# Decoder layer: differential attention, gated linear attention and a gated feed-forward block

A Trainium2 kernel in Tile, and a series of changes to it. Each change is traced through the code, then its result is given.

The kernel projects eight 128-token row blocks through column blocks of `w_proj`. Each operand of the projections and of the feed-forward products is split into a high and a low F32R part, and `mm3` forms these products from three accumulating matmuls. While the projections run, `order.tick` lets the `Order` object emit queued tasks of the `DiffHead` and `GlaPair` objects between matmuls; each task runs as one whole call. The feed-forward part forms seven block products per matrix product with shared PSUM accumulators (`X`, `Y` and `Z` in the gate and up products), and passes activations through `act_d` in DRAM. Tagged tiles rotate through a fixed number of slots: PSUM has four tags of two banks each, and a slot is refilled after the earlier tile's last access. Semaphores are generated from the tile accesses, and some stretches fix the order on the named engines with `manual_schedule`.

## The inputs

The reference program's inputs, by name, type and shape:

~~~text
x: float32 [1, 1024, 1024]
attn_norm_gain: float32 [1, 1024]
w_in: float32 [1, 1024, 3088]
q_norm_gain: float32 [1, 64]
k_norm_gain: float32 [1, 64]
lambda_q1: float32 [1, 64]
lambda_k1: float32 [1, 64]
lambda_q2: float32 [1, 64]
lambda_k2: float32 [1, 64]
diff_out_norm_gain: float32 [1, 128]
w_gla_gate_up: float32 [1, 16, 256]
b_gla_gate: float32 [1, 256]
gla_out_norm_gain: float32 [1, 128]
w_out: float32 [1, 1024, 1024]
ffn_norm_gain: float32 [1, 1024]
w_ffn_gate: float32 [1, 1024, 2816]
w_ffn_up: float32 [1, 1024, 2816]
w_ffn_down: float32 [1, 2816, 1024]
~~~

## The kernel

This version passes the check below. Parts that the changes do not touch are left out, as marked.

~~~python
import math
from contextlib import ExitStack
import concourse.bass as bass
import concourse.tile as tile
from concourse import mybir
from concourse.masks import make_identity, make_lower_triangular, make_upper_triangular
from concourse._compat import with_exitstack
F32 = mybir.dt.float32
F32R = mybir.dt.float32r
I32 = mybir.dt.int32
AF = mybir.ActivationFunctionType
ALU = mybir.AluOpType
AX = mybir.AxisListType
PSUM = bass.MemoryType.PSUM
DRAM = bass.MemoryType.DRAM
P = 128
T = 1024
D = 1024
NT = T // P
ND = D // P
DFF = 2816
NJ = DFF // P
EPS = 1e-6
LAMBDA_INIT = 0.8 - 0.6 * math.exp(-0.0)
NEG = -1.0e30
NLEV = 7
PACE = 0.8
CAP = 2.0
SLACK = 1.1
FIRST = 5
EDGE = 24
CONSTANTS_AT = 1
POOL = {mybir.EngineType.Pool}
COMPUTE = {mybir.EngineType.PE, mybir.EngineType.Activation, mybir.EngineType.DVE, mybir.EngineType.Pool}
ELEMENTWISE = {mybir.EngineType.Pool, mybir.EngineType.DVE, mybir.EngineType.Activation}
BLOCKS = [("D", 0), ("B", 0), ("A", 0), ("D", 1), ("B", 1), ("A", 1), ("D", 2), ("D", 3)]
def _block_cols(kind, i):
    if kind == "D":
        c = [(128 * i, 128), (512 + 128 * i, 128), (1024 + 128 * i, 128)]
        if i == 0:
            c.append((3072, 16))
        return c
    if kind == "A":
        return [(1536 + 128 * i, 128), (1792 + 128 * i, 128), (2048 + 256 * i, 128)]
    return [(2048 + 256 * i + 128, 128), (2560 + 256 * i, 256)]
BLOCK_COLS = [_block_cols(*b) for b in BLOCKS]
NIN = len(BLOCKS)
OUT_COLS = [(0, 384), (384, 384), (768, 256)]
BLOCK_N = [sum(n for _, n in c) for c in BLOCK_COLS] + [n for _, n in OUT_COLS]
BLOCK_OFF = [ND * sum(BLOCK_N[:i]) for i in range(len(BLOCK_N))]
HEAD_ORDER = [4, 5, 6, 7, 0, 1, 2, 3]
class Task:
    def __init__(self, fn, cost=0.0, preds=(), banks=None, rings=None, work=(0.0, 0.0)):
        self.fn, self.cost, self.preds, self.work = fn, cost, list(preds), work
        self.banks, self.rings = banks or {}, rings or {}
        self.end = None
class Order:
    RINGS = {"e": 4, "wT": 3}
    def __init__(self):
        self.now, self.credit, self.tasks = 0.0, 0.0, []
        self.free = {k: [0.0, 0.0] for k in ("s", "tr", "ms")}
        self.held = {k: [] for k in self.RINGS}
        self.busy = [0.0, 0.0]
    def load(self, *work):
        self.busy = [max(b, self.now) + w for b, w in zip(self.busy, work)]
        return max(self.busy)
    def take(self, ring, releaser=None):
        self.held[ring].append(releaser)
# ... lines 69 to 84 left out
    def run(self, t):
        self.tasks.remove(t)
        self.now = max(self.now, self.ready(t)) + t.cost
        for tag, (n, hold) in t.banks.items():
            f = self.free[tag] = sorted(self.free[tag])
            f[:n] = [self.now + hold] * n
        t.end = self.now
        t.done = self.load(*t.work) if max(t.work) > 0 else t.end
        t.fn()
    def step(self):
        for t in self.tasks:
            at = self.ready(t)
            if at is not None and at <= self.now:
                self.run(t)
                return t
        return None
    def tick(self, cost):
        self.now += cost
        self.credit = min(self.credit + PACE * cost, CAP)
        while self.credit > 0:
            t = self.step()
            if t is None:
                break
            self.credit -= t.cost
    def force(self, until=None):
        while self.tasks if until is None else until.end is None:
            if self.step() is None:
                at = [(r, i) for i, r in enumerate(self.ready(t) for t in self.tasks) if r is not None]
                self.run(self.tasks[min(at)[1]])
@with_exitstack
def decoder_layer(ctx: ExitStack, tc, xt, vecs, lams, w_proj, w_up, w_gu, w_dn, out):
    nc = tc.nc
    def pool(name, bufs=1, side="left", **k):
        return tc.tile_pool(name=name, bufs=bufs, side=side, reuse_waits="tile", **k)
# ... lines 119 to 123 left out
    psum = ctx.enter_context(tc.tile_pool(name="psum", bufs=2, space=PSUM))
    dram = ctx.enter_context(tc.tile_pool(name="dram", bufs=1, space=DRAM))
    ACT_SET = "natural_log_exp_and_others"
    nc.scalar.preload_act_table_set(ACT_SET)
    ident = const.tile([P, P], F32, name="ident")
    make_identity(nc, ident)
    ident8 = const.tile([P, P], F32, name="ident8")
    tri_incl = const.tile([P, P], F32, name="tri_incl")
    tri_strict = const.tile([P, P], F32, name="tri_strict")
    masks = const.tile([P, NLEV, 64], F32, name="masks")
    ndist = keep.tile([P, T], F32, name="ndist")
    vec = const.tile([P, 24], F32, name="vec")
    ones = const.tile([P, P], F32, name="ones")
    rsx = const.tile([P, NT], F32, name="rsx")
    nlam = const.tile([P, 1], F32, name="nlam")
    wu = const.tile([17, 256], F32, name="wu")
    glrT = const.tile([32, T], F32, name="glrT")
    slopes = [2.0 ** (-8.0 * (h + 1.0) / 4.0) for h in range(4)]
    def make_constants(tmp):
        lam4 = tmp.tile([P, 4, 64], F32, name="lam4")
        nc.vector.tensor_scalar_mul(ident8, ident, 0.125)
        make_upper_triangular(nc, tri_incl, val=1.0 / 16.0, diag=True)
        make_lower_triangular(nc, tri_strict, val=1.0 / 16.0, diag=False)
        nc.gpsimd.iota(ndist, pattern=[[1, T]], base=-(T - P), channel_multiplier=-1,
                       allow_small_or_imprecise_dtypes=True)
        nc.gpsimd.affine_select(out=ndist, in_=ndist, compare_op=ALU.is_ge, fill=NEG, base=T - P,
                                pattern=[[-1, T]], channel_multiplier=1)
        nc.gpsimd.memset(glrT, 1.0)
        nc.sync.dma_start(vec[:, 0:4], vecs[:, 0:4])
        nc.sync.dma_start(lam4, lams.rearrange("p (f d) -> p f d", d=64))
        nc.sync.dma_start(wu, w_up)
        for h in range(4):
            nc.vector.tensor_scalar_mul(vec[:, 4 + h : 5 + h], vec[:, 0:1], 0.125 / slopes[h])
        nc.vector.tensor_scalar_mul(vec[:, 2:3], vec[:, 2:3], 1.0 - LAMBDA_INIT)
        lp = tmp.tile([P, 2, 64], F32, name="lp")
        l2 = small.tile([P, 2], F32, name="l2", bufs=1)
        nc.vector.tensor_mul(lp, lam4[:, 0:4:2, :], lam4[:, 1:4:2, :])
        nc.vector.reduce_sum(l2, lp, axis=AX.X)
        nc.scalar.activation(l2, l2, AF.Exp)
        nc.vector.tensor_sub(nlam, l2[:, 1:2], l2[:, 0:1])
        nc.vector.tensor_scalar_add(nlam, nlam, -LAMBDA_INIT)
    def make_masks():
        nc.gpsimd.memset(masks, 1.0)
        for lv in range(NLEV):
            c = 1 << lv
            n = 64 // c
            mv = masks[:, lv, :].rearrange("p (n c) -> p n c", c=c)
            nc.gpsimd.affine_select(out=mv, in_=mv, compare_op=ALU.is_ge, fill=0.0, base=0,
                                    pattern=[[-2 * c, n], [0, c]], channel_multiplier=1)
            nc.gpsimd.affine_select(out=mv, in_=mv, compare_op=ALU.is_ge, fill=0.0, base=c - 1,
                                    pattern=[[2 * c, n], [0, c]], channel_multiplier=-1)
    def rstd(ss, n, width, name):
        a = small.tile([P, n], F32, name=f"{name}_a", tag=f"rs_a{n}")
        y = small.tile([P, n], F32, name=f"{name}_y", tag=f"rs_y{n}")
        u = small.tile([P, n], F32, name=f"{name}_u", tag=f"rs_u{n}")
        nc.vector.tensor_scalar(a, ss, 1.0 / width, EPS, ALU.mult, ALU.add)
        nc.scalar.activation(y, a, AF.Ln)
        nc.scalar.activation(y, y, AF.Exp, scale=-0.5)
        nc.vector.scalar_tensor_tensor(u, y, -0.5, y, ALU.mult, ALU.mult)
        nc.vector.tensor_mul(u, u, a)
        nc.vector.scalar_tensor_tensor(y, u, 1.5, y, ALU.add, ALU.mult)
        return y
    def split(raw, hi, lo):
        nc.scalar.copy(hi, raw)
        nc.vector.tensor_sub(lo, raw, hi.bitcast(F32))
    def split_scaled(src, gain, hi, lo):
        nc.scalar.activation(hi, src, AF.Copy, scale=gain)
        nc.vector.scalar_tensor_tensor(lo, src, gain, hi.bitcast(F32), ALU.mult, ALU.subtract)
    def mm3(ps, ah, al, bh, bl, first, last, **k):
        nc.tensor.matmul(ps, ah, bh, start=first, stop=False, **k)
        nc.tensor.matmul(ps, ah, bl, start=False, stop=False, **k)
        nc.tensor.matmul(ps, al, bh, start=False, stop=last, **k)
    def new_nt(half, what):
        h = ntp.tile([P, ND, 512], F32R, name=f"{what}h{half}", tag=f"nh{half}")
        l = ntp.tile([P, ND, 512], F32R, name=f"{what}l{half}", tag=f"nl{half}")
        return h, l
    def columns(t):
        return slice(P * (t % 4), P * (t % 4) + P)
    mixed_d = [[dram.tile([P, 512], F32, name=f"mixed{hf}_{c}") for c in range(ND)] for hf in range(2)]
    wctx, actx = ExitStack(), ExitStack()
    ctx.enter_context(pool("edge", 1, "right")).tile([P, EDGE], F32, name="edge")
# ... lines 205 to 212 left out
    def load_unit(b, d):
        split_unit(b, d, fetch_unit(b, d))
    def fetch_unit(b, d, first=None):
        n = BLOCK_N[b]
        if first is None:
            raw = wp.tile([P, n], F32, name=f"wr{b}_{d}", tag="wr", bufs=3)
        else:
            raw = first.tile([P, n], F32, name=f"wr{b}_{d}")
        o = BLOCK_OFF[b] + d * n
        nc.sync.dma_start(raw, w_proj[:, o : o + n])
        return raw
    def split_unit(b, d, raw):
        n = BLOCK_N[b]
        order.load(0.5, 0.5)
        h = wp.tile([P, n], F32R, name=f"wh{b}_{d}", tag="wh", bufs=9)
        l = wp.tile([P, n], F32R, name=f"wl{b}_{d}", tag="wl", bufs=9)
        if b < NIN:
            split_scaled(raw, vec[:, 8 + d : 9 + d], h, l)
        else:
            split(raw, h, l)
        wunits[b, d] = (h, l)
    def project(b, t, evac, first=None):
        n = BLOCK_N[b]
        ps = psum.tile([P, 512], F32, name=f"pp{b}_{t}", tag="s" if b == 0 and t in (2, 3) else "mm")
        nh, nl = nT[t // 4]
        sl = slice(P * (t % 4), P * (t % 4) + P)
        for d in range(ND):
            mm3(ps[:, :n], nh[:, d, sl], nl[:, d, sl], *wunits[b, d], d == 0, d == ND - 1)
            order.tick(3 * n / 2400)
        if first is not None:
            first(t, ps)
        if t % 4 == 0:
            make_room(BLOCKS[b][0])
        evac(t, ps)
        order.load(0.3, 0.4)
    def emit_mixed(hf, c, om):
        pt = psum.tile([P, 512], F32, name=f"pmx{hf}_{c}", tag="tr")
        for i in range(4):
            nc.tensor.transpose(pt[:, P * i : P * i + P], om[:, i, :], ident)
        if mixT[hf] is not None:
            g = vec[:, 2:3] if c < 4 else vec[:, 3:4]
            split_scaled(pt, g, mixT[hf][0][:, c, :], mixT[hf][1][:, c, :])
        else:
            order.take("wT")
            mt = dp.tile([P, 512], F32, name=f"mt{hf}_{c}", tag="wT", bufs=3)
            nc.scalar.copy(mt, pt)
            nc.sync.dma_start(mixed_d[hf][c], mt)
            spilled[hf].append(c)
    class DiffHead:
        def __init__(self, h):
            self.h = h
            self.stg, self.v, self.qk, self.gl = [None, None], [None, None], {}, {}
            self.w, self.wT, self.oss, self.r = {}, {}, {}, {}
        def evac(self, t, ps):
            h, hf, i = self.h, t // 4, t % 4
            if i == 0:
                self.stg[hf] = sp.tile([P, 4, 256], F32, name=f"stg{h}_{hf}", tag="stg", bufs=3)
                self.v[hf] = dp.tile([P, 4, P], F32, name=f"v{h}_{hf}", tag="v", bufs=3)
            rs = rsx[:, t : t + 1]
            nc.scalar.mul(self.stg[hf][:, i, :], ps[:, 0:256], rs)
            nc.vector.tensor_scalar_mul(self.v[hf][:, i, :], ps[:, 256:384], rs)
            if h == 0:
                if i == 0:
                    self.gl[hf] = small.tile([P, 4, 16], F32, name=f"gl{hf}", tag="gl", bufs=2)
                nc.vector.tensor_scalar_mul(self.gl[hf][:, i, :], ps[:, 384:400], rs)
        def low_rank(self, hf, gl):
            pg = psum.tile([P, 512], F32, name=f"pg{hf}", tag="tr")
            for i in range(4):
                nc.tensor.transpose(pg[0:16, P * i : P * i + P], gl[:, i, :], ident)
            nc.vector.tensor_copy(glrT[0:16, 512 * hf : 512 * hf + 512], pg[0:16, :])
        def normed(self, hf):
            h, s = self.h, self.stg[hf]
            order.take("e")
            sq = ep.tile([P, 4, 256], F32, name=f"dsq{h}_{hf}", tag="e")
            nc.scalar.activation(sq, s, AF.Square)
            ss = small.tile([P, 16], F32, name=f"dss{h}_{hf}", tag="ss16")
            nc.vector.reduce_sum(ss, sq.rearrange("p a (g d) -> p (a g) d", d=64), axis=AX.X)
            rs = rstd(ss, 16, 64, f"d{h}_{hf}")
            sv = s.rearrange("p a (g d) -> p (a g) d", d=64)
            nc.vector.tensor_mul(sv, sv, rs.unsqueeze(2).to_broadcast([P, 16, 64]))
        def turned(self, hf):
            h, s = self.h, self.stg[hf]
            for j, (nm, gc) in enumerate((("q", 4 + h), ("k", 1))):
                pt = psum.tile([P, 512], F32, name=f"p{nm}{h}_{hf}", tag="tr")
                for i in range(4):
                    nc.tensor.transpose(pt[:, P * i : P * i + P], s[:, i, P * j : P * j + P], ident)
                hi = dp.tile([P, 512], F32R, name=f"{nm}h{h}_{hf}", tag=f"{nm}h{hf}", bufs=1)
                lo = dp.tile([P, 512], F32R, name=f"{nm}l{h}_{hf}", tag=f"{nm}l{hf}", bufs=1)
                split_scaled(pt, vec[:, gc : gc + 1], hi, lo)
                self.qk[nm, hf] = (hi, lo)
            self.oss[hf] = small.tile([P, 4], F32, name=f"oss{h}_{hf}", tag="oss")
            self.r[hf] = small.tile([P, 4, 2], F32, name=f"r{h}_{hf}", tag="r")
        def scores(self, i, ch, user):
# ... lines 306 to 310 left out
            if ch == 0:
                self.nm = small.tile([P, 2, 2], F32, name=f"nm{h}_{i}", tag="nm")
                order.take("e", user)
                order.take("e")
                self.e = [ep.tile([P, T], F32, name=f"e{h}_{i}_{m}", tag="e") for m in range(2)]
            nm, e = self.nm, self.e
            n = min(512, cols - 512 * ch)
            ps = [psum.tile([P, 512], F32, name=f"s{h}_{i}_{m}_{ch}", tag="s") for m in range(2)]
# ... lines 319 to 331 left out
            l = small.tile([P, 2], F32, name=f"l{h}_{i}", tag="l")
# ... lines 333 to 337 left out
            cf = small.tile([P, 1], F32, name=f"cf{h}_{i}", tag="cf")
# ... lines 339 to 341 left out
        def weights(self, i, user):
            h, w = self.h, self.w.pop(i)
            for g in range((i + 4) // 4):
                n = min(4, i + 1 - 4 * g)
                pt = psum.tile([P, 512], F32, name=f"pw{h}_{i}_{g}", tag="tr")
# ... lines 347 to 350 left out
                wT = dp.tile([P, 512], F32, name=f"wT{h}_{i}_{g}", tag="wT", bufs=3)
                nc.scalar.copy(wT[:, : P * n], pt[:, : P * n])
                self.wT[i, g] = wT
        def outputs(self, i):
            h, iq = self.h, i % 4
            if iq == 0:
                self.om = dp.tile([P, 4, P], F32, name=f"om{h}_{i // 4}", tag="om", bufs=1)
            po = psum.tile([P, 512], F32, name=f"po{h}_{i}", tag="ms")
# ... lines 359 to 363 left out
            jk = ep.tile([P, P], F32, name=f"jk{h}_{i}", tag="jk", bufs=1)
            nc.scalar.activation(jk, po[:, 0:P], AF.Square, accum_out=self.oss[i // 4][:, iq : iq + 1])
            if iq == 3:
                hf, om = i // 4, self.om
                r0 = self.r[hf][:, :, 0]
                r2 = small.tile([P, 4], F32, name=f"r2{h}_{hf}", tag="r2")
# ... lines 370 to 374 left out
        def tasks(self, hf):
            h = self.h
            add = order.tasks.append
            N = Task(lambda: self.normed(hf), rings={"e": 1}, work=(2.8, 1.3))
            Q = Task(lambda: self.turned(hf), 0.86, [(N, 5.5 * SLACK)], {"tr": (2, 1.8)}, work=(1.3, 1.2))
# ... lines 380 to 386 left out
            for i in range(4 * hf, 4 * hf + 4):
                cols = P * (i + 1)
                nch = (cols + 511) // 512
                O = Task(lambda i=i: self.outputs(i), 0.213 * (i + 1), (), {"ms": (1, 0.7)},
                         work=(1.2 if i % 4 == 3 else 0.0, 0.4))
                W = Task(lambda i=i, O=O: self.weights(i, O), 0.107 * (i + 1), (), {"tr": (nch, 0.9)}, {"wT": nch},
                         work=(0.0, 0.1 * nch + 0.0008 * cols))
                for ch in range(nch):
                    n = min(512, cols - 512 * ch)
                    S = Task(lambda i=i, ch=ch, W=W: self.scores(i, ch, W), n / 400, [prev_s],
# ... lines 397 to 410 left out
            X = Task(lambda: emit_mixed(hf, h, self.om), 0.43, [(O, 4.0 * SLACK)], {"tr": (1, 0.9)}, {"wT": 1},
# ... lines 412 to 418 left out
    class GlaPair:
        def __init__(self, p):
            self.p = p
            self.stg, self.v, self.g, self.at = {}, {}, {}, {}
            self.S, self.XQ, self.g4 = None, {}, {}
        def evac_b(self, t, ps):
            p, hf, i = self.p, t // 4, t % 4
            if i == 0:
                self.g[hf] = gp.tile([P, 4, 256], F32, name=f"go{p}_{hf}", tag="go", bufs=2)
                self.v[hf] = gp.tile([P, 4, 256], F32, name=f"gv{p}_{hf}", tag="gv", bufs=2)
            rs = rsx[:, t : t + 1]
            nc.scalar.mul(self.g[hf][:, i, :], ps[:, 128:384], rs)
            nc.vector.tensor_scalar_mul(self.v[hf][:, i, P : 2 * P], ps[:, 0:128], rs)
        def evac_a(self, t, ps):
            p, hf, i = self.p, t // 4, t % 4
            if i == 0:
                self.stg[hf] = sp.tile([P, 4, 256], F32, name=f"gstg{p}_{hf}", tag="stg", bufs=3)
            rs = rsx[:, t : t + 1]
            nc.scalar.mul(self.stg[hf][:, i, :], ps[:, 0:256], rs)
            nc.vector.tensor_scalar_mul(self.v[hf][:, i, 0:P], ps[:, 256:384], rs)
        def silu(self, hf):
            g = self.g[hf]
            order.take("e")
            e = ep.tile([P, 4, 256], F32, name=f"gs{self.p}_{hf}", tag="e")
            nc.scalar.activation(e, g, AF.Abs)
            nc.scalar.activation(e, e, AF.Exp, scale=-1.0)
            nc.scalar.activation(e, e, AF.Ln, bias=1.0)
            e2, g2 = (a.rearrange("p a k -> p (a k)") for a in (e, g))
            nc.vector.scalar_tensor_tensor(e2, g2, 0.0, e2, ALU.min, ALU.subtract)
            nc.scalar.activation(e, e, AF.Exp)
            nc.gpsimd.tensor_mul(g, g, e)
        def gates(self, hf, user):
            p = self.p
            pz = psum.tile([P, 512], F32, name=f"pz{p}_{hf}", tag="ms")
# ... lines 453 to 457 left out
            g = ep.tile([P, 512], F32, name=f"ge{p}_{hf}", tag="e")
# ... lines 459 to 463 left out
        def turned(self, hf):
            p, s = self.p, self.stg[hf]
            pq = psum.tile([P, 512], F32, name=f"pgq{p}_{hf}", tag="tr")
            pk = psum.tile([P, 512], F32, name=f"pgk{p}_{hf}", tag="tr")
# ... lines 468 to 472 left out
            self.kT = gp.tile([P, 512], F32, name=f"gkT{p}_{hf}", tag="gkT", bufs=1)
# ... lines 474 to 477 left out
        def prepare(self, hf):
            p, s, g4 = self.p, self.stg[hf], self.g4[hf]
            pb = psum.tile([P, 512], F32, name=f"pb{p}_{hf}", tag="ms")
            pf = psum.tile([P, 512], F32, name=f"pf{p}_{hf}", tag="ms")
# ... lines 482 to 487 left out
            self.bT = gp.tile([P, 512], F32, name=f"bT{p}_{hf}", tag="bT", bufs=1)
            nc.scalar.copy(self.bT, pb)
            qd = self.qd = gp.tile([P, 512], F32, name=f"qd{p}_{hf}", tag="qd", bufs=1)
            nc.scalar.activation(qd, pb, AF.Exp)
            kd = self.kd = gp.tile([P, 4, P], F32, name=f"kd{p}_{hf}", tag="kd", bufs=1)
            nc.scalar.activation(kd.rearrange("p a k -> p (a k)"), pf, AF.Exp)
            self.dl = small.tile([P, 4], F32, name=f"dl{p}_{hf}", tag="dl")
# ... lines 495 to 499 left out
            self.dg = small.tile([P, 8], F32, name=f"dg{p}_{hf}", tag="dg")
            order.take("e")
            dj = ep.tile([P, 4, P], F32, name=f"dj{p}_{hf}", tag="e")
            nc.vector.tensor_mul(dj, s[:, :, 0:P], s[:, :, P : 2 * P])
            nc.vector.reduce_sum(self.dg, dj.rearrange("p a (h k) -> p (a h) k", k=64), axis=AX.X)
        def factors(self, hf, i):
            p = self.p
            X = gp.tile([P, NLEV, P], F32, name=f"X{p}_{hf}_{i}", tag="X", bufs=2)
            Q = gp.tile([P, NLEV, 2, 64], F32, name=f"Q{p}_{hf}_{i}", tag="Q", bufs=2)
            o = slice(P * i, P * i + P)
            v4 = lambda a, c: a.rearrange("p (n h c) -> p n h c", h=2, c=c)
            for lv in range(NLEV):
                c = 1 << lv
                xv, bv = v4(X[:, lv, :], c), v4(self.bT[:, o], c)
                ref = bv[:, :, 0, c - 1 : c].to_broadcast([P, 64 // c, c])
                eng = nc.gpsimd if lv < 3 else nc.vector
                eng.tensor_sub(xv[:, :, 0, :], ref, bv[:, :, 0, :])
                eng.tensor_sub(xv[:, :, 1, :], bv[:, :, 1, :], ref)
            nc.scalar.activation(X, X, AF.Exp)
            for lv in range(NLEV):
                c = 1 << lv
                xv = v4(X[:, lv, :], c)
                nc.vector.tensor_mul(
                    Q[:, lv].rearrange("p g (n c) -> p g n c", c=c),
                    xv[:, :, 1, :].unsqueeze(1).to_broadcast([P, 2, 64 // c, c]),
                    self.qT[:, :, o].rearrange("p g (n h c) -> p g n h c", h=2, c=c)[:, :, :, 1, :])
            for eng, lvs in ((nc.gpsimd, slice(0, 2)), (nc.vector, slice(2, NLEV))):
                eng.tensor_mul(X[:, lvs], X[:, lvs],
                               self.kT[:, o].unsqueeze(1).to_broadcast([P, lvs.stop - lvs.start, P]))
            self.XQ[i] = (X, Q)
        def intra(self, hf, i):
            p, (X, Q) = self.p, self.XQ.pop(i)
            at = gp.tile([P, 2, P], F32, name=f"at{p}_{hf}_{i}", tag="at", bufs=3)
            for hh in range(2):
                nc.scalar.mul(at[:, hh, :], ident8, self.dg[:, 2 * i + hh : 2 * i + hh + 1])
            for lvs in ((0, 1, 2, 3), (4, 5, 6)):
                pa = psum.tile([P, 4, 2, 64], F32, name=f"pa{p}_{hf}_{i}_{lvs[0]}", tag="ms")
                for k, lv in enumerate(lvs):
                    nc.tensor.matmul(pa[:, k], X[:, lv, :], Q[:, lv], start=True, stop=True)
                for k, lv in enumerate(lvs):
                    c = 1 << lv
                    ov = at.rearrange("p g (n h c) -> p g n h c", h=2, c=c)[:, :, :, 1, :]
                    mv = masks[:, lv, :].rearrange("p (n c) -> p n c", c=c).bitcast(I32)
                    nc.vector.copy_predicated(ov, mv.unsqueeze(1).to_broadcast([P, 2, 64 // c, c]),
                                              pa[:, k].rearrange("p g (n c) -> p g n c", c=c))
            self.at[hf, i] = at
        def outputs(self, hf, i):
            p, w = self.p, 4 * hf + i
            if i == 0:
                self.om = gp.tile([P, 4, 256], F32, name=f"gom{p}_{hf}", tag="gom", bufs=1)
            at, v, qd, kd = self.at[hf, i], self.v[hf], self.qd, self.kd
            po = psum.tile([P, 512], F32, name=f"pgo{p}_{w}", tag="ms")
# ... lines 552 to 557 left out
            if w < NT - 1:
                pu = psum.tile([P, 512], F32, name=f"pu{p}_{w}", tag="ms")
                S = states[w % 2]
# ... lines 561 to 574 left out
        def finish(self, hf):
            p, om, gate = self.p, self.om, self.g[hf]
            order.take("e")
            sq = ep.tile([P, 4, 256], F32, name=f"gsq{p}_{hf}", tag="e")
            nc.scalar.activation(sq, om, AF.Square)
            ss = small.tile([P, 8], F32, name=f"gss{p}_{hf}", tag="ss8")
# ... lines 581 to 585 left out
        def mixed(self, hf):
            for hh in range(2):
                emit_mixed(hf, 4 + 2 * self.p + hh, self.om[:, :, P * hh : P * hh + P])
        def tasks(self, hf):
# ... lines 590 to 592 left out
            A = Task(lambda: self.turned(hf), 0.86, (), {"tr": (2, 1.6)}, work=(0.0, 1.4))
            G = Task(lambda: self.prepare(hf), 1.71, [(A, 0.0)], {"ms": (2, 1.6)}, {"e": 1}, (2.6, 1.5))
            Z = Task(lambda: self.gates(hf, G), 0.86, (), {"ms": (1, 3.0)}, {"e": 1}, (0.7, 1.8))
# ... lines 596 to 603 left out
            F, I, O = [], [], []
# ... lines 605 to 618 left out
            X = Task(lambda: self.mixed(hf), 0.86, [(O[3], 7.0 * SLACK)], {"tr": (2, 0.9)}, {"wT": 2},
# ... lines 620 to 627 left out
    def make_room(kind):
        for ring, n in {"D": (("stg", 3), ("v", 3)), "A": (("stg", 3),), "B": (("gv", 2),)}[kind]:
            taken[ring] += 1
            i = taken[ring] - 1 - n
            if i >= 0:
                order.force(released[ring][i])
    taken = {"stg": 0, "v": 0, "gv": 0}
    xq = {}
    def row_factor(t, ps):
        o = slice(BLOCK_N[0], BLOCK_N[0] + 1)
        nc.tensor.matmul(ps[:, o], xq[t], ones[:, 0:1], start=True, stop=True)
        nc.vector.tensor_copy(rsx[:, t : t + 1], rstd(ps[:, o], 1, D, f"x{t}"))
    def project_first(t):
        project(0, t, heads[0].evac, row_factor)
    xctx = ExitStack()
    xin = xctx.enter_context(pool("xin"))
    def load_xt(t):
        raw = xin.tile([P, ND, P], F32, name=f"xt{t}", tag="xt", bufs=4)
        for g in range(2 if t == 0 else 1):
            d = slice(4 * g, 4 * g + 4) if t == 0 else slice(0, ND)
            nc.sync.dma_start(raw[:, d, :], xt[t].rearrange("p (d c) -> p d c", c=P)[:, d, :])
        return raw
    def split_xt(t, raw):
        h, l = nT[t // 4]
        for g in range(2):
            d = slice(4 * g, 4 * g + 4)
            split(raw[:, d, :], h[:, d, columns(t)], l[:, d, columns(t)])
    def squares(t, raw):
        sq = xin.tile([P, ND, P], F32, name=f"xq{t}", tag="xq", bufs=2)
        xq[t] = xin.tile([P, P], F32, name=f"xs{t}")
        nc.scalar.activation(sq, raw, AF.Square)
        for n in (4, 2):
            nc.gpsimd.tensor_add(sq[:, 0:n, :], sq[:, 0:n, :], sq[:, n : 2 * n, :])
        nc.gpsimd.tensor_add(xq[t], sq[:, 0, :], sq[:, 1, :])
    def prepare_xt(t):
        if t + 2 < NT:
            xr.append(load_xt(t + 2))
        split_xt(t, xr[t])
        squares(t, xr[t])
    with tc.manual_schedule(engines=ELEMENTWISE):
        nc.sync.dma_start(vec[:, 8:24], vecs[:, 4:20])
        nc.gpsimd.memset(ones, 1.0)
        xr = [load_xt(0)]
        raw0 = []
        for d in range(ND):
            raw0.append(fetch_unit(0, d, xin))
            if d == 3:
                xr.append(load_xt(1))
        split_xt(0, xr[0])
        for d in range(ND):
            split_unit(0, d, raw0[d])
            if d == 3:
                squares(0, xr[0])
                xr.append(load_xt(2))
        for t in range(1, 3):
            prepare_xt(t)
        for t in range(FIRST):
            project_first(t)
            prepare_xt(t + 3)
            if t == CONSTANTS_AT:
                make_constants(xin)
# ... lines 689 to 692 left out
    def open_gla():
        nonlocal gp, gqT, states
        xctx.close()
        gp = gctx.enter_context(pool("gp"))
        states = [gp.tile([P, 256], F32, name=f"S{k}") for k in range(2)]
        gqT = gp.tile([P, 2, 512], F32, name="gqT")
        for S in states + [gqT]:
            nc.gpsimd.memset(S, 0.0)
# ... lines 701 to 726 left out
    hs = [[hp.tile([P, 512], F32, name=f"h{hf}_{c}") for c in range(ND)] for hf in range(2)]
    h_d = [[dram.tile([P, 512], F32, name=f"hd{hf}_{c}") for c in range(ND)] for hf in range(2)]
    def load_mixed(half):
        for c in spilled[half]:
            raw = hp.tile([P, 512], F32, name=f"mx{half}_{c}", tag="mx", bufs=2)
            nc.sync.dma_start(raw, mixed_d[half][c])
            g = vec[:, 2:3] if c < 4 else vec[:, 3:4]
            split_scaled(raw, g, mixT[half][0][:, c, :], mixT[half][1][:, c, :])
    fctx = ExitStack()
    raws = {}
    def load_gu(pr):
        for m in range(2):
            raw = fw.tile([P, ND, 256], F32, name=f"fr{pr}_{m}", tag="fr", bufs=2)
            nc.sync.dma_start(raw, w_gu[pr, m].rearrange("p (d j) -> p d j", j=256))
            raws[pr, m] = raw
    rsh = ndist
    def rstd_begin(hf):
        ps = psum.tile([P, 512], F32, name=f"hn{hf}", tag="ms")
        nc.tensor.matmul(ps, ones, sums[hf], start=True, stop=True)
        y = rsh[:, 512 * hf : 512 * hf + 512]
        nc.vector.tensor_scalar(sums[hf], ps, 1.0 / D, EPS, ALU.mult, ALU.add)
        nc.scalar.activation(y, sums[hf], AF.Ln)
        nc.scalar.activation(y, y, AF.Exp, scale=-0.5)
    def rstd_end(hf):
        u = fq.tile([P, 512], F32, name=f"u{hf}", tag="u2", bufs=2)
        y = rsh[:, 512 * hf : 512 * hf + 512]
        nc.vector.scalar_tensor_tensor(u, y, -0.5, y, ALU.mult, ALU.mult)
        nc.vector.tensor_mul(u, u, sums[hf])
        nc.vector.scalar_tensor_tensor(y, u, 1.5, y, ALU.add, ALU.mult)
    def put_b(hf, c):
        h = hs[hf][c]
        sq = sums[hf] if c == 0 else hp.tile([P, 512], F32, name=f"sq{c}_{hf}", tag="sq", bufs=2)
        nc.scalar.activation(sq, h, AF.Square)
        if c > 0:
            nc.vector.tensor_add(sums[hf], sums[hf], sq)
        nc.scalar.mul(Bf[2 * hf + c // 4][:, c % 4, :], h, vec[:, 16 + c : 17 + c])
    def minus(dst, a, b, d):
        nc.vector.tensor_sub(dst[:, d, :], a[:, d, :], b[:, d, :])
    def split_b(hf, c):
        split(Bf[2 * hf + c // 4][:, c % 4, :], mT[hf][0][:, c, :], mT[hf][1][:, c, :])
# ... lines 767 to 772 left out
    for k, (o, n) in enumerate(OUT_COLS):
        b = NIN + k
        left = list(range(ND)) if k + 1 < len(OUT_COLS) else []
        for hf in range(2):
            if k == 0 and hf == 1:
# ... lines 778 to 780 left out
                Bf = [bp.tile([P, 4, 512], F32, name=f"Bf{i}", tag=f"B{i}") for i in range(4)]
                fw = fctx.enter_context(pool("fw", 1, "right"))
                sums = [fw.tile([P, 512], F32, name=f"hq{i}") for i in range(2)]
                for cc in range(n // P):
                    put_b(0, cc)
            for cc in range(n // P):
                c, w = o // P + cc, slice(P * cc, P * cc + P)
                ps = psum.tile([P, 512], F32, name=f"po_{c}_{hf}", tag="mm")
# ... lines 789 to 818 left out
    act_d = [dram.tile([P, 7, 512], F32, name=f"act{pr}") for pr in range(NJ // 2)]
    A_OF = {1: 0, 7: 1, 2: 2, 4: 3, 6: 4, 5: 5, 3: 6}
    bop = {"B11": [a[:, 0:4, :] for a in mT[0]], "B21": [a[:, 4:8, :] for a in mT[0]],
           "T1": [a[:, 0:4, :] for a in mT[1]], "B22": [a[:, 4:8, :] for a in mT[1]]}
    for nm in ("T2", "T3", "T4"):
        bop[nm] = [fl.tile([P, 4, 512], F32R, name=f"{nm}{p}") for p in "hl"]
    def b_operands():
        T1, B21, B12, B22 = Bf
        def put(nm, src, d):
            split(src[:, d, :], bop[nm][0][:, d, :], bop[nm][1][:, d, :])
        for d in range(4):
# ... lines 830 to 848 left out
    def a_operands(pr, m):
# ... lines 850 to 852 left out
        def cut(src, nm):
            h = fw.tile([P, 4, P], F32R, name=f"u{nm}h{pr}_{m}", tag="uh", bufs=4)
            l = fw.tile([P, 4, P], F32R, name=f"u{nm}l{pr}_{m}", tag="ul", bufs=4)
            split(src, h, l)
            return h, l
        def sub(op, a, b, nm):
            r = fq.tile([P, 4, P], F32, name=f"{nm}f{pr}_{m}", tag="sf", bufs=4)
            eng = nc.vector if pr == 0 else nc.gpsimd
            (eng.tensor_sub if op == "-" else eng.tensor_add)(r, a, b)
            return r
# ... lines 863 to 869 left out
        S3 = sub("-", A11, A21, "S3")
        yield cut(S4, "e")
        yield cut(S3, "f")
        yield cut(A22, "g")
    def product(ps, a, b, first):
        for d in range(4):
            mm3(ps, a[0][:, d, :], a[1][:, d, :], b[0][:, d, :], b[1][:, d, :], first and d == 0, d == 3,
                skip_group_check=not first)
    def token_sums(q, sm, k):
        if k == 0:
            nc.vector.tensor_sub(q[:, 1, :], q[:, 0, :], q[:, 1, :])
            nc.vector.tensor_sub(sm[:, 0, :], q[:, 3, :], q[:, 1, :])
            nc.vector.tensor_add(sm[:, 1, :], sm[:, 0, :], q[:, 0, :])
        else:
            nc.vector.tensor_sub(sm[:, 2, :], q[:, 2, :], sm[:, 0, :])
    def new_sm(pr):
        return fq.tile([P, 3, 512], F32, name=f"sm{pr}", tag="sm", bufs=1)
    def put_act(pr, q, sm):
        nc.sync.dma_start(act_d[pr][:, 0:4, :], q)
        nc.sync.dma_start(act_d[pr][:, 4:7, :], sm)
    def first_rest(gt, ac):
        halves = [slice(0, 2), slice(2, 4)]
        flat = lambda a, h: a[:, h, :].rearrange("p q c -> p (q c)")
        for hf in range(2):
            rstd_end(hf)
        for h in halves:
            nc.vector.tensor_mul(flat(gt, h), flat(gt, h), rsh)
            nc.scalar.activation(flat(gt, h), flat(gt, h), AF.Silu)
        yield
        for h in halves:
            nc.vector.tensor_mul(flat(gt, h), flat(gt, h), rsh)
            nc.vector.tensor_mul(flat(ac, h), flat(ac, h), flat(gt, h))
        yield
        sm = new_sm(0)
        for k in range(2):
            token_sums(ac, sm, k)
        put_act(0, ac, sm)
        yield
    for pr in range(NJ // 2):
# ... lines 909 to 911 left out
        X = [psum.tile([P, 512], F32, name=f"X{pr}_{m}", tag=("mm", "ms")[pr % 2]) for m in range(2)]
        Y = [psum.tile([P, 512], F32, name=f"Y{pr}_{m}", tag="s") for m in range(2)]
        Z = [psum.tile([P, 512], F32, name=f"Z{pr}_{m}", tag="tr") for m in range(2)]
        gt = bp.tile([P, 4, 512], F32, name=f"gt{pr}", tag=f"B{2 + pr % 2}")
        ac = bp.tile([P, 4, 512], F32, name=f"ac{pr}", tag=f"B{pr % 2}")
        quarter = lambda q: ac[:, q, :]
        tokens = lambda q: rsh[:, 512 * (q % 2) : 512 * (q % 2) + 512]
        def snap(ps, nm, m):
            r = fq.tile([P, 512], F32, name=f"{nm}{pr}_{m}", tag=nm, bufs=2)
            nc.scalar.copy(r, ps)
            return r
        def read(m, q, ps, add):
            dst = gt[:, q, :] if m == 0 else quarter(q)
            if add is not None:
                nc.vector.tensor_add(dst, ps, add)
            elif m == 0:
                nc.vector.tensor_mul(dst, ps, tokens(q))
            else:
                nc.vector.tensor_mul(dst, gt[:, q, :], ps)
        def rest(m, q, add):
            g = gt[:, q, :]
            if m == 0:
                if add is not None:
                    nc.vector.tensor_mul(g, g, tokens(q))
                nc.scalar.activation(g, g, AF.Silu)
                nc.vector.tensor_mul(g, g, tokens(q))
            elif add is not None:
                nc.gpsimd.tensor_mul(quarter(q), quarter(q), g)
        def result(m, q, ps, add):
            read(m, q, ps, add)
            rest(m, q, add)
        p1, p5, u2 = [None] * 2, [None] * 2, [None] * 2
        def both(ps, b, first, then):
            if pr == 0 and b not in ("B11", "B21"):
                next(bsteps)
            for m in range(2):
                product(ps[m], next(ops[m]), bop[b], first)
                then(m)
        def snap1(m):
            p1[m] = snap(X[m], "p1", m)
        def snap5(m):
            p5[m] = snap(Z[m], "p5", m)
        def snap2(m):
            u2[m] = snap(X[m], "u2", m)
        if pr == 0:
            both(X, "B11", True, snap1)
            both(Y, "B21", True, lambda m: None)
            both(Z, "T1", True, snap5)
            for hf in range(2):
                rstd_begin(hf)
            for m in range(2):
                read(m, 0, Y[m], p1[m])
            both(X, "T2", False, snap2)
            both(Z, "B22", False, lambda m: read(m, 1, Z[m], u2[m]))
            both(X, "T3", False, lambda m: read(m, 3, X[m], p5[m]))
            both(X, "T4", False, lambda m: nc.scalar.copy((gt, ac)[m][:, 2, :], X[m]))
            left = first_rest(gt, ac)
            continue
        both(X, "B11", True, snap1)
        if pr == 1:
            next(left)
        both(Y, "B21", True, lambda m: result(m, 0, Y[m], p1[m]))
        if pr == 1:
            next(left)
        both(Z, "T1", True, snap5)
        both(X, "T2", False, snap2)
        if pr == 1:
            next(left)
        both(Z, "B22", False, lambda m: result(m, 1, Z[m], u2[m]))
        if pr + 1 < NJ // 2:
            both(X, "T3", False, lambda m: result(m, 3, X[m], p5[m]))
            both(X, "T4", False, lambda m: result(m, 2, X[m], None))
            sm = new_sm(pr)
            token_sums(ac, sm, 0)
            token_sums(ac, sm, 1)
            put_act(pr, ac, sm)
    cuts = [[next(ops[m]) for m in range(2)] for _ in range(2)]
    tail = ExitStack()
    tail.enter_context(tc.manual_schedule(engines=COMPUTE))
    for m in range(2):
        product(X[m], cuts[0][m], bop["T3"], False)
        read(m, 3, X[m], p5[m])
    for m in range(2):
        product(X[m], cuts[1][m], bop["T4"], False)
    ntctx.close()
    NB = NJ // 2
    with pool("da") as da, pool("dw") as dw:
        B = {q: [da.tile([P, 512], F32, name=f"B{q}_{j}") for j in range(NB)]
             for q in ("11",)}
        ORDER = (1, 2, 7, 6, 5, 3, 4)
        steps = [(i, j) for i in ORDER for j in range(NB)]
        CUT, LOAD = 3, 8
        b_left = [("21", j) for j in range(NB)] + [(q, j) for j in range(NB) for q in ("22", "12")]
        araw, ab = {}, {}
        def load_b(q, j):
            nc.sync.dma_start(B[q][j], w_dn[int(q[1]) - 1, 2 * j + int(q[0]) - 1])
        def load_step(n):
# ... lines 1009 to 1011 left out
            araw[n] = da.tile([P, 512], F32, name=f"A{i}_{j}", tag="ar", bufs=LOAD + 2)
# ... lines 1013 to 1018 left out
        def cut(src, nm, tag):
            h = dw.tile([P, 512], F32R, name=f"{nm}h", tag=f"{tag}h", bufs=CUT + 2)
            l = dw.tile([P, 512], F32R, name=f"{nm}l", tag=f"{tag}l", bufs=CUT + 2)
            split(src, h, l)
            return h, l
        def operand_b(i, j):
# ... lines 1025 to 1030 left out
            elif i in (5, 4):
                t = dw.tile([P, 512], F32, name=f"T{i}_{j}", tag="sb", bufs=3)
# ... lines 1033 to 1035 left out
        def cut_step(n):
            if n < len(steps):
                i, j = steps[n]
                ab[i, j] = cut(araw.pop(n), f"da{i}_{j}", "ca"), cut(operand_b(i, j), f"db{i}_{j}", "cb")
        def banks(nm, tags):
            return [psum.tile([P, 512], F32, name=f"{nm}{k}", tag=tags[k // 2]) for k in range(4)]
        def multiply(i, ps, first, beside=(), then=None):
            beside = list(beside)
            n0 = ORDER.index(i) * NB
# ... lines 1045 to 1053 left out
            if then is not None:
                for k in range(4):
                    for j in range(NB - 2, NB):
                        one(i, j, k, ps, first)
                    then(k)
        def one(i, j, k, ps, first):
            a, b = ab[i, j]
            sl = slice(P * k, P * k + P)
            mm3(ps[k], b[0][:, sl], b[1][:, sl], a[0], a[1], first and j == 0, j == NB - 1,
                skip_group_check=not first)
        def load_h(q, k):
            hr = dw.tile([P, 512], F32, name=f"hr{q}_{k}", tag="hr", bufs=4)
            nc.sync.dma_start(hr, h_d[int(q[0]) - 1][4 * (int(q[1]) - 1) + k])
            return hr
        def last(q, k, r, x):
            nc.vector.tensor_add(r, r, x)
            hf, c = int(q[0]) - 1, 4 * (int(q[1]) - 1) + k
            nc.sync.dma_start(out[P * c : P * c + P, 512 * hf : 512 * hf + 512], r)
        def residual(q, k, r):
            nc.vector.tensor_add(r, r, load_h(q, k))
# ... lines 1074 to 1076 left out
        cut_step(1)
        rest(0, 3, p5[0])
        rest(1, 3, p5[1])
        read(0, 2, X[0], None)
        cut_step(2)
        rest(0, 2, None)
        sm = new_sm(pr)
        token_sums(ac, sm, 0)
        read(1, 2, X[1], None)
        token_sums(ac, sm, 1)
        put_act(pr, ac, sm)
        fctx.close()
        dlp = tail.enter_context(pool("dl", 1, "right"))
        B.update({q: [dlp.tile([P, 512], F32, name=f"B{q}_{j}") for j in range(NB)] for q in ("21", "22", "12")})
        p1, p7, c22 = ([dlp.tile([P, 512], F32, name=f"{nm}_{k}") for k in range(4)] for nm in ("p1", "p7", "c22"))
        def both(k):
            nc.vector.tensor_add(c22[k], V[k], p1[k])
            nc.vector.tensor_add(p7[k], V[k], p7[k])
        K = range(4)
        U = banks("U", ("ms", "s"))
        multiply(1, U, True, then=lambda k: nc.scalar.copy(p1[k], U[k]))
        multiply(2, U, False)
        V = banks("V", ("mm", "tr"))
# ... lines 1100 to 1102 left out
        W = banks("W", ("ms", "s"))
# ... lines 1104 to 1110 left out
def _layout(inputs):
# ... lines 1112 to 1114 left out
    vecs = np.concatenate([
        col(np.tile(g["q_norm_gain"][0], 2)), col(np.tile(g["k_norm_gain"][0], 2)),
# ... lines 1117 to 1136 left out
_NAMES = ["xt", "vecs", "lams", "w_proj", "w_up", "w_gu", "w_dn"]
def kernel(**inputs):
# ... lines 1139 to 1143 left out
    for name, a in zip(_NAMES, _layout(inputs)):
        arrays[f"in_{name}"] = a
        args.append(nc.dram_tensor(f"in_{name}", a.shape, mybir.dt.from_np(a.dtype), kind="ExternalInput").ap())
    o = nc.dram_tensor("out_0", (D, T), F32, kind="ExternalOutput").ap()
# ... lines 1148 to 1152 left out
~~~

## The check

Each version is built for the chip and then run in the instruction-level simulator with its race detector on. The run must end, and the outputs must be finite and agree with the reference within bounds. A version can fail by a data race (a PSUM bank conflict among them), a semaphore race, a deadlock, NaN or inf, wrong values, a read of memory that it has not written, or a refusal by the build. The simulator fills memory that was never written with NaN and refuses most reads of bytes that still belong to an earlier tile. Tile gives a tile its slot at its first write; tiles of one tag take their slots in the order in which the code first writes them, while other ready work may be reordered; a deadlock over slots is found when the kernel is built.

## Change 1, to the kernel above

~~~diff
--- before.py
+++ after.py
@@ -29,7 +29,6 @@
 SLACK = 1.1
 FIRST = 5
 EDGE = 24
-CONSTANTS_AT = 1
 POOL = {mybir.EngineType.Pool}
 COMPUTE = {mybir.EngineType.PE, mybir.EngineType.Activation, mybir.EngineType.DVE, mybir.EngineType.Pool}
 ELEMENTWISE = {mybir.EngineType.Pool, mybir.EngineType.DVE, mybir.EngineType.Activation}
@@ -231,20 +230,23 @@
         else:
             split(raw, h, l)
         wunits[b, d] = (h, l)
-    def project(b, t, evac, first=None):
+    def new_pp(b, t):
+        return psum.tile([P, 512], F32, name=f"pp{b}_{t}", tag="s" if b == 0 and t in (2, 3) else "mm")
+    def row_tiles(b, t, ps, ds):
         n = BLOCK_N[b]
-        ps = psum.tile([P, 512], F32, name=f"pp{b}_{t}", tag="s" if b == 0 and t in (2, 3) else "mm")
         nh, nl = nT[t // 4]
-        sl = slice(P * (t % 4), P * (t % 4) + P)
-        for d in range(ND):
-            mm3(ps[:, :n], nh[:, d, sl], nl[:, d, sl], *wunits[b, d], d == 0, d == ND - 1)
+        for d in ds:
+            mm3(ps[:, :n], nh[:, d, columns(t)], nl[:, d, columns(t)], *wunits[b, d], d == 0, d == ND - 1)
             order.tick(3 * n / 2400)
-        if first is not None:
-            first(t, ps)
+    def taken_out(b, t, ps, evac):
         if t % 4 == 0:
             make_room(BLOCKS[b][0])
         evac(t, ps)
         order.load(0.3, 0.4)
+    def project(b, t, evac):
+        ps = new_pp(b, t)
+        row_tiles(b, t, ps, range(ND))
+        taken_out(b, t, ps, evac)
     def emit_mixed(hf, c, om):
         pt = psum.tile([P, 512], F32, name=f"pmx{hf}_{c}", tag="tr")
         for i in range(4):
@@ -635,23 +637,31 @@
     xq = {}
     def row_factor(t, ps):
         o = slice(BLOCK_N[0], BLOCK_N[0] + 1)
-        nc.tensor.matmul(ps[:, o], xq[t], ones[:, 0:1], start=True, stop=True)
+        nc.tensor.matmul(ps[:, o], xq[t], ones[:, 0:1], start=False, stop=True, skip_group_check=True)
         nc.vector.tensor_copy(rsx[:, t : t + 1], rstd(ps[:, o], 1, D, f"x{t}"))
-    def project_first(t):
-        project(0, t, heads[0].evac, row_factor)
+    def project_first(t, at=4):
+        ps = new_pp(0, t)
+        row_tiles(0, t, ps, range(at))
+        row_factor(t, ps)
+        row_tiles(0, t, ps, range(at, ND))
+        taken_out(0, t, ps, heads[0].evac)
     xctx = ExitStack()
     xin = xctx.enter_context(pool("xin"))
     def load_xt(t):
-        raw = xin.tile([P, ND, P], F32, name=f"xt{t}", tag="xt", bufs=4)
-        for g in range(2 if t == 0 else 1):
-            d = slice(4 * g, 4 * g + 4) if t == 0 else slice(0, ND)
-            nc.sync.dma_start(raw[:, d, :], xt[t].rearrange("p (d c) -> p d c", c=P)[:, d, :])
+        raw = new_xt(t)
+        load_rows(t, raw, slice(0, ND))
         return raw
+    def new_xt(t):
+        return xin.tile([P, ND, P], F32, name=f"xt{t}", tag="xt", bufs=4)
+    def load_rows(t, raw, d):
+        nc.sync.dma_start(raw[:, d, :], xt[t].rearrange("p (d c) -> p d c", c=P)[:, d, :])
+    def split_rows(t, raw, d):
+        h, l = nT[t // 4]
+        split(raw[:, d, :], h[:, d, columns(t)], l[:, d, columns(t)])
+    halves = (slice(0, 4), slice(4, ND))
     def split_xt(t, raw):
-        h, l = nT[t // 4]
-        for g in range(2):
-            d = slice(4 * g, 4 * g + 4)
-            split(raw[:, d, :], h[:, d, columns(t)], l[:, d, columns(t)])
+        for d in halves:
+            split_rows(t, raw, d)
     def squares(t, raw):
         sq = xin.tile([P, ND, P], F32, name=f"xq{t}", tag="xq", bufs=2)
         xq[t] = xin.tile([P, P], F32, name=f"xs{t}")
@@ -660,32 +670,56 @@
             nc.gpsimd.tensor_add(sq[:, 0:n, :], sq[:, 0:n, :], sq[:, n : 2 * n, :])
         nc.gpsimd.tensor_add(xq[t], sq[:, 0, :], sq[:, 1, :])
     def prepare_xt(t):
-        if t + 2 < NT:
-            xr.append(load_xt(t + 2))
+        if t + 1 < NT:
+            xr.append(load_xt(t + 1))
         split_xt(t, xr[t])
         squares(t, xr[t])
     with tc.manual_schedule(engines=ELEMENTWISE):
         nc.sync.dma_start(vec[:, 8:24], vecs[:, 4:20])
         nc.gpsimd.memset(ones, 1.0)
-        xr = [load_xt(0)]
+        xr = [new_xt(0)]
         raw0 = []
-        for d in range(ND):
-            raw0.append(fetch_unit(0, d, xin))
-            if d == 3:
-                xr.append(load_xt(1))
-        split_xt(0, xr[0])
-        for d in range(ND):
+        load_rows(0, xr[0], halves[0])
+        raw0.append(fetch_unit(0, 0, xin))
+        load_rows(0, xr[0], halves[1])
+        raw0 += [fetch_unit(0, d, xin) for d in range(1, 4)]
+        xr.append(load_xt(1))
+        raw0 += [fetch_unit(0, d, xin) for d in range(4, ND)]
+        xr.append(load_xt(2))
+        split_rows(0, xr[0], halves[0])
+        split_unit(0, 0, raw0[0])
+        split_rows(0, xr[0], halves[1])
+        for d in range(1, 4):
             split_unit(0, d, raw0[d])
-            if d == 3:
-                squares(0, xr[0])
-                xr.append(load_xt(2))
-        for t in range(1, 3):
-            prepare_xt(t)
-        for t in range(FIRST):
-            project_first(t)
-            prepare_xt(t + 3)
-            if t == CONSTANTS_AT:
-                make_constants(xin)
+        squares(0, xr[0])
+        split_xt(1, xr[1])
+        for d in range(4, ND):
+            split_unit(0, d, raw0[d])
+        xr.append(load_xt(3))
+        squares(1, xr[1])
+        split_xt(2, xr[2])
+        squares(2, xr[2])
+        pp = [new_pp(0, t) for t in range(2)]
+        for d in (range(4), range(4, ND)):
+            for t in range(2):
+                row_tiles(0, t, pp[t], d)
+        row_factor(0, pp[0])
+        prepare_xt(3)
+        taken_out(0, 0, pp[0], heads[0].evac)
+        ps = new_pp(0, 2)
+        row_tiles(0, 2, ps, range(3))
+        row_factor(1, pp[1])
+        taken_out(0, 1, pp[1], heads[0].evac)
+        row_tiles(0, 2, ps, range(3, ND))
+        row_factor(2, ps)
+        prepare_xt(4)
+        taken_out(0, 2, ps, heads[0].evac)
+        make_constants(xin)
+        prepare_xt(5)
+        project_first(3, 5)
+        prepare_xt(6)
+        project_first(4)
+        prepare_xt(7)
         make_masks()
     gctx = ExitStack()
     gp = gqT = states = None
~~~

The change reorders the opening: row blocks 0 and 1 interleave over two PSUM tiles, loads run one block ahead after a longer prologue, and `row_factor` becomes a `start=False` matmul, for some blocks inside the open group. Two things are to be checked: whether `row_factor`'s column of `ps` has its written-bits clear at that matmul, and whether each `xt` slot is fully read before `load_xt` refills it.

`BLOCK_N[0]` is 384 + 16 = 400, so `row_tiles` writes columns 0 to 399 of `ps` and `row_factor` writes column 400 alone. A `[P, 512]` F32 tile holds 2048 bytes per partition, which is one bank. The `d == 0` matmul has `start=True`; the Trainium skill's page on PSUM states that this clears the written-bits of the whole bank in every quadrant written, here all four.

Each `row_factor` comes after that matmul on its own tile: after all eight `d` steps for blocks 0, 1 and 2, after five for block 3, after four for block 4, where `at` keeps its default, as in any other call `project_first(t)`. Accesses to one bank of one tile keep code order. Column 400 is clear, so the matmul overwrites it; with `start=False` it clears nothing, and columns 0 to 399 go on accumulating.

Blocks 0 to 3 fill the four `xt` slots. `prepare_xt(3)` to `prepare_xt(6)` load blocks 4 to 7 over blocks 0 to 3, whose `split_rows` and `squares` are all issued earlier. `prepare_xt(7)` loads nothing, and `xr[t]` is block `t` throughout.

Verdict: it passes the check.

Result: the version passed the check.

## Change 2, on top of change 1

~~~diff
--- before.py
+++ after.py
@@ -44,6 +44,7 @@
     return [(2048 + 256 * i + 128, 128), (2560 + 256 * i, 256)]
 BLOCK_COLS = [_block_cols(*b) for b in BLOCKS]
 NIN = len(BLOCKS)
+LEVELS = ((0, 1, 2, 3), (4, 5, 6))
 OUT_COLS = [(0, 384), (384, 384), (768, 256)]
 BLOCK_N = [sum(n for _, n in c) for c in BLOCK_COLS] + [n for _, n in OUT_COLS]
 BLOCK_OFF = [ND * sum(BLOCK_N[:i]) for i in range(len(BLOCK_N))]
@@ -518,23 +519,23 @@
                 eng.tensor_sub(xv[:, :, 0, :], ref, bv[:, :, 0, :])
                 eng.tensor_sub(xv[:, :, 1, :], bv[:, :, 1, :], ref)
             nc.scalar.activation(X, X, AF.Exp)
-            for lv in range(NLEV):
-                c = 1 << lv
-                xv = v4(X[:, lv, :], c)
-                nc.vector.tensor_mul(
-                    Q[:, lv].rearrange("p g (n c) -> p g n c", c=c),
-                    xv[:, :, 1, :].unsqueeze(1).to_broadcast([P, 2, 64 // c, c]),
-                    self.qT[:, :, o].rearrange("p g (n h c) -> p g n h c", h=2, c=c)[:, :, :, 1, :])
-            for eng, lvs in ((nc.gpsimd, slice(0, 2)), (nc.vector, slice(2, NLEV))):
-                eng.tensor_mul(X[:, lvs], X[:, lvs],
-                               self.kT[:, o].unsqueeze(1).to_broadcast([P, lvs.stop - lvs.start, P]))
+            for lvs in LEVELS:
+                for lv in lvs:
+                    c = 1 << lv
+                    xv = v4(X[:, lv, :], c)
+                    nc.vector.tensor_mul(
+                        Q[:, lv].rearrange("p g (n c) -> p g n c", c=c),
+                        xv[:, :, 1, :].unsqueeze(1).to_broadcast([P, 2, 64 // c, c]),
+                        self.qT[:, :, o].rearrange("p g (n h c) -> p g n h c", h=2, c=c)[:, :, :, 1, :])
+                r = slice(lvs[0], lvs[-1] + 1)
+                nc.vector.tensor_mul(X[:, r], X[:, r], self.kT[:, o].unsqueeze(1).to_broadcast([P, len(lvs), P]))
             self.XQ[i] = (X, Q)
         def intra(self, hf, i):
             p, (X, Q) = self.p, self.XQ.pop(i)
             at = gp.tile([P, 2, P], F32, name=f"at{p}_{hf}_{i}", tag="at", bufs=3)
             for hh in range(2):
                 nc.scalar.mul(at[:, hh, :], ident8, self.dg[:, 2 * i + hh : 2 * i + hh + 1])
-            for lvs in ((0, 1, 2, 3), (4, 5, 6)):
+            for lvs in LEVELS:
                 pa = psum.tile([P, 4, 2, 64], F32, name=f"pa{p}_{hf}_{i}_{lvs[0]}", tag="ms")
                 for k, lv in enumerate(lvs):
                     nc.tensor.matmul(pa[:, k], X[:, lv, :], Q[:, lv], start=True, stop=True)
@@ -635,14 +636,14 @@
                 order.force(released[ring][i])
     taken = {"stg": 0, "v": 0, "gv": 0}
     xq = {}
-    def row_factor(t, ps):
-        o = slice(BLOCK_N[0], BLOCK_N[0] + 1)
-        nc.tensor.matmul(ps[:, o], xq[t], ones[:, 0:1], start=False, stop=True, skip_group_check=True)
-        nc.vector.tensor_copy(rsx[:, t : t + 1], rstd(ps[:, o], 1, D, f"x{t}"))
+    def row_factor(t):
+        ps = psum.tile([P, 512], F32, name=f"rf{t}", tag="tr")
+        nc.tensor.matmul(ps[:, :1], xq[t], ones[:, 0:1], start=True, stop=True)
+        nc.vector.tensor_copy(rsx[:, t : t + 1], rstd(ps[:, :1], 1, D, f"x{t}"))
     def project_first(t, at=4):
         ps = new_pp(0, t)
         row_tiles(0, t, ps, range(at))
-        row_factor(t, ps)
+        row_factor(t)
         row_tiles(0, t, ps, range(at, ND))
         taken_out(0, t, ps, heads[0].evac)
     xctx = ExitStack()
@@ -703,15 +704,15 @@
         for d in (range(4), range(4, ND)):
             for t in range(2):
                 row_tiles(0, t, pp[t], d)
-        row_factor(0, pp[0])
+        row_factor(0)
         prepare_xt(3)
         taken_out(0, 0, pp[0], heads[0].evac)
         ps = new_pp(0, 2)
         row_tiles(0, 2, ps, range(3))
-        row_factor(1, pp[1])
+        row_factor(1)
         taken_out(0, 1, pp[1], heads[0].evac)
         row_tiles(0, 2, ps, range(3, ND))
-        row_factor(2, ps)
+        row_factor(2)
         prepare_xt(4)
         taken_out(0, 2, ps, heads[0].evac)
         make_constants(xin)
~~~

The change gives `row_factor` its own PSUM tile of tag `tr` with a `start=True` matmul, and makes `factors` form `Q` and scale `X` per group of `LEVELS`, wholly on the vector engine. Two things are to be checked: whether the `rf` tiles share the two `tr` slots with the queued tasks without a cycle of waits, and whether every `Q[:, lv]` reads `X` before `kT` scales it.

An `rf` tile has one writer, the matmul in `row_factor`, and one reader, the `tensor_scalar` that opens `rstd`. Queued work reaches the tag through `run`, which calls `t.fn()` to its end; `low_rank`, the head's `turned` and `emit_mixed` each fill their tile by transposes and read it out in that same call, and `weights` copies its `pt` out in the call that creates it. The pair tasks need `gp`, which is `None` until `open_gla`. So for its slot each `rf` matmul waits only for readers issued before it, and none of those readers waits for a later `rf`. No circle can form. The tile is a bank of its own, so its `start=True` leaves the bits of the open `pp` group alone.

`LEVELS` covers levels 0 to 3 and 4 to 6, seven in all. In the first pass four `Q[:, lv]` products read `X`, then `r = slice(0, 4)` scales those levels. Levels 4 to 6 are still unscaled when their three products read them, and `slice(4, 7)` scales them afterwards. Both uses are tracked accesses of `X`, in this order on one engine. Each level is read before its scaling and scaled once.

Verdict: it passes the check.

Result: the version passed the check.

## Change 3, to the kernel above

~~~diff
--- before.py
+++ after.py
@@ -660,8 +660,8 @@
             nc.gpsimd.tensor_add(sq[:, 0:n, :], sq[:, 0:n, :], sq[:, n : 2 * n, :])
         nc.gpsimd.tensor_add(xq[t], sq[:, 0, :], sq[:, 1, :])
     def prepare_xt(t):
-        if t + 2 < NT:
-            xr.append(load_xt(t + 2))
+        if t + 1 < NT:
+            xr.append(load_xt(t + 1))
         split_xt(t, xr[t])
         squares(t, xr[t])
     with tc.manual_schedule(engines=ELEMENTWISE):
~~~

The change makes `prepare_xt(t)` load row block `t + 1` instead of `t + 2`, and leaves the prologue that fills `xr` as it was. Two things are to be checked: whether `xr[t]` holds row block `t` at every call of `prepare_xt(t)`, and whether the sequence of `load_xt` calls fits the four `xt` slots, each refilled only after its last reader.

The prologue appends `load_xt(0)`, `load_xt(1)` and, at `d == 3`, `load_xt(2)`, so `xr` has three entries before `for t in range(1, 3)`. `prepare_xt(1)` then appends `load_xt(2)` a second time: `xr[3]` is row block 2. `prepare_xt(2)` appends block 3 as `xr[4]`. The first pass of the `FIRST` loop calls `prepare_xt(3)`, whose `split_xt(3, xr[3])` puts block 2 into the columns of block 3 in `nT[0]`, and `squares` forms the matching sums of squares. From there `xr[t]` is block `t - 1` for `t` from 3 to 7. Block 7 lands in `xr[8]`, which nothing reads.

Nine loads pass through four slots. The fifth to ninth refill the entries 0 to 4 of `xr`, and each of those was split and squared in an earlier call, so no slot is overwritten too soon and every wait is met.

The projections of tokens 384 to 1023 therefore use tokens 128 places earlier. Their queries, keys, values and gates are finite but belong to other rows, and the layer's output is wrong there.

Verdict: it gives wrong values.

Result: the version gave wrong values.

~~~text
output 0 (1, 1024, 1024): relative error 1.109e+00 (under 2e-2 is asked for); farthest at (0, 850, 591): 64.73196411132812 for -51.99916458129883
~~~
